# A change to a kernel

A Trainium2 kernel in Tile. Each change is traced through the code before it is run; then its result is given, and at the end why.

## The inputs

From the reference program:

~~~python
D_MODEL = 1024
BATCH = 1
SEQ = 1024
DEPTH = 1
ATT_HEADS = 8
HEAD_DIM = 64
D_ATT = ATT_HEADS * HEAD_DIM
Q_BLOCK = 128
ATT_SCALE = HEAD_DIM ** -0.5
FORGET_BIAS_MEAN = 2.0
D_CONV = 256
CONV_WIDTH = 31
POOL_WINDOWS = (2, 4, 8, 16)
N_POOL = len(POOL_WINDOWS)
POOL_GROUP = 64
D_POOL = N_POOL * POOL_GROUP
D_MIX = D_ATT + D_CONV + D_POOL
D_IN = 3 * D_ATT + ATT_HEADS + 2 * D_CONV + D_POOL
D_FF = 2816
FFN_CONV_WIDTH = 3
EPS = 1e-6
NEG = -1e30
kernel_name = 'hybrid_fox_conformer_pool_block'
_drawn_inputs = setup_inputs
def setup_inputs(seed: int = 0) -> dict:
    key = jax.random.key(seed)
    ks = jax.random.split(key, 20)
    f32 = jnp.float32
    L = DEPTH
    def nrm(k, shape, scale):
        return jax.random.normal(k, shape, f32) * scale
    return {
        'x': nrm(ks[0], (BATCH, SEQ, D_MODEL), 1.0),
        'norm1_g': 1.0 + nrm(ks[1], (L, D_MODEL), 0.02),
        'w_in': nrm(ks[2], (L, D_MODEL, D_IN), D_MODEL ** -0.5),
        'b_f': FORGET_BIAS_MEAN + nrm(ks[3], (L, ATT_HEADS), 0.5),
        'q_norm_g': 1.0 + nrm(ks[4], (L, HEAD_DIM), 0.02),
        'k_norm_g': 1.0 + nrm(ks[5], (L, HEAD_DIM), 0.02),
        'conv_dw_w': nrm(ks[6], (L, CONV_WIDTH, D_CONV), CONV_WIDTH ** -0.5),
        'conv_dw_b': nrm(ks[7], (L, D_CONV), 0.02),
        'conv_ln_g': 1.0 + nrm(ks[8], (L, D_CONV), 0.02),
        'conv_ln_b': nrm(ks[9], (L, D_CONV), 0.02),
        'conv_pw_w': nrm(ks[10], (L, D_CONV, D_CONV), D_CONV ** -0.5),
        'pool_w': nrm(ks[11], (L, N_POOL, POOL_GROUP, POOL_GROUP), POOL_GROUP ** -0.5),
        'pool_scale': 1.0 + nrm(ks[12], (L, D_POOL), 0.1),
        'w_out': nrm(ks[13], (L, D_MIX, D_MODEL), D_MIX ** -0.5),
        'norm2_g': 1.0 + nrm(ks[14], (L, D_MODEL), 0.02),
        'w_up': nrm(ks[15], (L, D_MODEL, 2 * D_FF), D_MODEL ** -0.5),
        'ffn_dw_w': nrm(ks[16], (L, FFN_CONV_WIDTH, 2 * D_FF), FFN_CONV_WIDTH ** -0.5),
        'w_down': nrm(ks[17], (L, D_FF, D_MODEL), D_FF ** -0.5),
    }
def setup_inputs(seed=0):
    import zlib
    import numpy as np
    out = dict(_drawn_inputs(seed))
    spreads = {}
    factors = {'norm1_g': 3.933,
     'q_norm_g': 8.0,
     'k_norm_g': 8.0,
     'conv_dw_b': 4.931,
     'conv_ln_g': 26.554,
     'conv_ln_b': 24.68,
     'norm2_g': 4.339}
    for name, (base, spread) in spreads.items():
        noise = np.random.default_rng([zlib.crc32(name.encode()), seed]).standard_normal(out[name].shape)
        drawn = base * np.exp(spread * noise) if base else spread * noise
        out[name] = __import__('jax').numpy.asarray(drawn.astype(out[name].dtype))
    for name, factor in factors.items():
        out[name] = (out[name] * factor).astype(out[name].dtype)
    return out
~~~

## The kernel

This version passes the check below. Parts that the changes do not touch are left out, as marked.

~~~python
from contextlib import ExitStack
import concourse.bass as bass
import concourse.tile as tile
from concourse import mybir
from concourse.masks import make_identity
from concourse._compat import with_exitstack
F32 = mybir.dt.float32
F32R = mybir.dt.float32r
BF16 = mybir.dt.bfloat16
AF = mybir.ActivationFunctionType
ALU = mybir.AluOpType
AX = mybir.AxisListType
PSUM = bass.MemoryType.PSUM
P = 128
S = 1024
D = 1024
NT = S // P
KT = D // P
H = 8
DH = 64
D_IN = 2312
C_V, C_A, C_B, C_P = 1024, 1544, 1800, 2056
D_FF = 2816
NF = D_FF // P
CW = 31
PAD = CW - 1
EPS = 1e-6
BIG = 1e30
PC_G1, PC_CB, PC_LG, PC_LB, PC_PS = 0, 8, 10, 12, 14
PC_QG, PC_KG, PC_DW, PC_FW, PC_BF = 16, 17, 18, 80, 212
PC_N = 220
@with_exitstack
def tile_hybrid_block(ctx: ExitStack, tc: tile.TileContext, x: bass.AP, xT: bass.AP, prm: bass.AP,
                      g2: bass.AP, w_in: bass.AP, conv_pw: bass.AP, pool_w: bass.AP, w_out: bass.AP,
                      w_up: bass.AP, w_down: bass.AP, out: bass.AP):
    nc = tc.nc
    left = dict(side="left")
    right = dict(side="right")
    def split(dst_hi, dst_lo, src, lo=None):
        nc.scalar.copy(out=dst_hi, in_=src)
        (lo or nc.vector).tensor_tensor(out=dst_lo, in0=src, in1=dst_hi.bitcast(F32), op=ALU.subtract)
    def mm3(ps, a_hi, a_lo, b_hi, b_lo, first, last, more=False):
        nc.tensor.matmul(ps, a_hi, b_hi, start=first, stop=False, skip_group_check=more)
        nc.tensor.matmul(ps, a_hi, b_lo, start=False, stop=False, skip_group_check=more)
        nc.tensor.matmul(ps, a_lo, b_hi, start=False, stop=last, skip_group_check=more)
    const = ctx.enter_context(tc.tile_pool(name="const", bufs=1, **left))
    mxa = ctx.enter_context(tc.tile_pool(name="mxa", bufs=2, **left))
    ctx.enter_context(tc.tile_pool(name="edge", bufs=1, **right)).tile([P, 8], F32, name="edge")
    s8 = ctx.enter_context(tc.tile_pool(name="s8", bufs=6, **right))
    par = const.tile([P, PC_N], F32, name="par")
    nc.sync.dma_start(out=par, in_=prm)
    def pc(col):
        return par[:, col:col + 1]
    ident = const.tile([P, P], F32, name="ident")
    make_identity(nc, ident)
    sel = const.tile([64, H], F32R, name="sel")
    nc.vector.tensor_tensor(out=sel, in0=ident[0:64, 0:8], in1=ident[0:64, 32:40], op=ALU.add)
    ident_b = const.tile([P, P], BF16, name="ident_b")
    nc.vector.tensor_copy(out=ident_b, in_=ident)
    mask_b = const.tile([P, P], BF16, name="mask_b")
    nc.gpsimd.memset(mask_b, 0.0)
    nc.gpsimd.affine_select(out=mask_b, in_=mask_b, pattern=[[-1, P]], compare_op=ALU.is_ge, fill=BIG, base=0,
                            channel_multiplier=1)
    nhalf = const.tile([P, H], F32, name="nhalf")
    nc.vector.memset(nhalf, -0.5)
    nqg = const.tile([P, 1], F32, name="nqg")
    nc.vector.tensor_scalar(out=nqg, in0=pc(PC_QG), scalar1=-(DH ** -0.5), scalar2=None, op0=ALU.mult)
    def rsqrt(dst, ss, n, cols):
        nc.gpsimd.tensor_scalar(out=dst, in0=ss, scalar1=1.0 / n, scalar2=EPS, op0=ALU.mult, op1=ALU.add)
        nc.gpsimd.tensor_tensor(out=dst, in0=dst, in1=nhalf[:, 0:cols], op=ALU.pow)
    cum_ctx = ExitStack()
    cumx = cum_ctx.enter_context(tc.tile_pool(name="cump", bufs=1, **right)).tile([64, S], F32R, name="cumx")
    rstd = const.tile([P, NT], F32, name="rstd")
    pa = ExitStack()
    hp = pa.enter_context(tc.tile_pool(name="hp", bufs=1, **left))
    wp = pa.enter_context(tc.tile_pool(name="wp", bufs=16, **left))
    tp_ = pa.enter_context(tc.tile_pool(name="tp_", bufs=3, **left))
    pa2 = ExitStack()
    rp = pa2.enter_context(tc.tile_pool(name="rp", bufs=5, **right))
    sp = pa2.enter_context(tc.tile_pool(name="sp", bufs=2, **right))
    psS_ctx = ExitStack()
    psS = psS_ctx.enter_context(tc.tile_pool(name="psS", bufs=2, space=PSUM))
    pmm = pa.enter_context(tc.tile_pool(name="pmm", bufs=4, space=PSUM))
    ptp = pa.enter_context(tc.tile_pool(name="ptp", bufs=2, space=PSUM))
    def raw(shape, name):
        t = rp.tile([P, 1056], F32, name=name, tag="raw")
        return t[0:shape[0], 0:shape[1]]
    def mmps():
        return pmm.tile([P, 512], F32, name="mm", tag="mm")
    def tpps():
        return ptp.tile([P, 512], F32, name="tp", tag="tp")
    hT = [[hp.tile([P, S], F32R, name=f"h{p}_{k}") for k in range(KT)] for p in "hl"]
    hhi, hlo = hT
    def load_xT(k):
        xr = raw((P, S), "xr")
        if k > 0:
            nc.sync.dma_start(out=xr, in_=xT[k * P:(k + 1) * P, :])
        for half in range(2):
            sl = slice(half * 512, half * 512 + 512)
            if k == 0:
                nc.sync.dma_start(out=xr[:, sl], in_=xT[0:P, sl])
            nc.scalar.activation(out=hhi[k][:, sl], in_=xr[:, sl], func=AF.Copy, scale=pc(PC_G1 + k))
            nc.vector.scalar_tensor_tensor(out=hlo[k][:, sl], in0=xr[:, sl], scalar=pc(PC_G1 + k),
                                           in1=hhi[k][:, sl].bitcast(F32), op0=ALU.mult, op1=ALU.subtract)
    wt = {}
    def load_w(k, c0, widths, lo=None):
        n = sum(widths)
        wr = raw((P, n), "wr")
        nc.sync.dma_start(out=wr, in_=w_in[k * P:(k + 1) * P, c0:c0 + n])
        o = 0
        for w in widths:
            t = wp.tile([P, 2, 272], F32R, name="w", tag="w")
            split(t[:, 0, 0:w], t[:, 1, 0:w], wr[:, o:o + w], lo)
            wt[(c0 + o, k)] = t
            o += w
    mcp = [mxa.tile([P, 4, 512], F32, name=f"mcp{g}", tag="mx") for g in range(2)]
    u = s8.tile([P, 2, 1056], F32, name="u", tag="s8")
    acc = s8.tile([P, 2, 1056], F32, name="acc", tag="s8")
    vv = [s8.tile([P, 2112], F32, name=f"v{i}", tag="s8")[:, 0:2048].rearrange("p (t c) -> p t c", t=NT)
          for i in range(2)]
    rb = s8.tile([P, 2112], F32, name="rb", tag="s8")[:, 0:S]
    put = s8.tile([P, 2, 1056], F32, name="pu", tag="s8")
    xst = [v.rearrange("p t c -> p (t c)")[:, a * D:(a + 1) * D] for v in vv for a in range(2)]
    pd = sp.tile([P, 2, 16], F32, name="pd", bufs=1)
    pw_hl = sp.tile([P, 2, 2, P], F32R, name="pw_hl", bufs=1)
    cw_hl = sp.tile([P, 2, 2, 256], F32R, name="cw_hl", bufs=1)
    fgt = sp.tile([P, NT, H], F32, name="fgt", bufs=1)
    nc.vector.memset(u[:, :, 0:PAD], 0.0)
    feats = [("b", 0), ("a", 0), ("b", 1), ("a", 1), ("p", 0), ("p", 1)]
    c_of = {"a": C_A, "b": C_B, "p": C_P}
    def feat_mm(ps, f, k, half):
        kind, i = f
        t = wt[(c_of[kind], k)]
        sl = slice(half * 512, half * 512 + 512)
        ws = slice(i * P, (i + 1) * P)
        mm3(ps, t[:, 0, ws], t[:, 1, ws], hhi[k][:, sl], hlo[k][:, sl], k == 0, k == KT - 1)
    def feat_evac(pss, f, half):
        kind, i = f
        sl = slice(half * 512, half * 512 + 512)
        if kind == "b":
            ub = u[:, i, PAD + half * 512:PAD + half * 512 + 512]
            nc.vector.tensor_tensor(out=ub, in0=pss, in1=rb[:, sl], op=ALU.mult)
            nc.scalar.activation(out=ub, in_=ub, func=AF.Sigmoid)
        if kind == "a":
            ua = u[:, i, PAD + half * 512:PAD + half * 512 + 512]
            ar = raw((P, 512), "ar")
            nc.vector.tensor_tensor(out=ar, in0=pss, in1=rb[:, sl], op=ALU.mult)
            nc.gpsimd.tensor_tensor(out=ua, in0=ar, in1=ua, op=ALU.mult)
        else:
            nc.vector.tensor_tensor(out=pu[i][:, 16 + half * 512:528 + half * 512], in0=pss, in1=rb[:, sl],
                                    op=ALU.mult)
    def x_stats(t):
        xt = xst[t % 4]
        nc.sync.dma_start(out=xt, in_=x[t * P:(t + 1) * P, :])
        nc.scalar.activation(out=xt, in_=xt, func=AF.Square, accum_out=ssq[:, t:t + 1])
    ones = sp.tile([P, P], F32, name="ones", bufs=1)
    nc.vector.memset(ones, 1.0)
    ssq = sp.tile([P, NT], F32, name="ssq", bufs=1)
    pu = []
    def row_bcast(half):
        ts = slice(half * 4, half * 4 + 4)
        rsqrt(rstd[:, ts], ssq[:, ts], D, 4)
        dg = acc[:, half, 0:512]
        for j in range(4):
            nc.vector.tensor_scalar(out=dg[:, j * P:(j + 1) * P], in0=ident,
                                    scalar1=rstd[:, half * 4 + j:half * 4 + j + 1], scalar2=None, op0=ALU.mult)
        ps = tpps()
        nc.tensor.matmul(ps, ones, dg, start=True, stop=True)
        nc.vector.tensor_copy(out=rb[:, half * 512:half * 512 + 512], in_=ps)
    def pool_work():
        pos = sp.tile([P, 16], F32, name="pos", bufs=1)
        nc.gpsimd.iota(pos, pattern=[[1, 16]], base=1, channel_multiplier=0,
                       allow_small_or_imprecise_dtypes=True)
        invw = sp.tile([P, 2], F32, name="invw", bufs=1)
        for g, w in enumerate((2, 4, 8, 16)):
            rows = slice((g % 2) * 64, (g % 2) * 64 + 64)
            nc.vector.tensor_scalar(out=pd[rows, g // 2, :], in0=pos[rows], scalar1=float(w), scalar2=None,
                                    op0=ALU.min)
            nc.vector.memset(invw[rows, g // 2:g // 2 + 1], 1.0 / w)
        nc.vector.reciprocal(out=pd, in_=pd)
        for i in range(2):
            cur = pu[i]
            for s in range(2 if i == 0 else 4):
                sh = 1 << s
                last = s == (1 if i == 0 else 3)
                nxt = raw((P, 1056), "pn")
                nc.vector.memset(nxt[:, 0:16], 0.0)
                rows = slice(64, P) if last else slice(0, P)
                nc.vector.tensor_tensor(out=nxt[rows, 16:16 + S], in0=cur[rows, 16:16 + S],
                                        in1=cur[rows, 16 - sh:16 - sh + S], op=ALU.add)
                if last:
                    nc.vector.tensor_copy(out=nxt[0:64, 16:16 + S], in_=cur[0:64, 16:16 + S])
                cur = nxt
                yield
            ui = pu[i][:, 16:16 + S]
            m16 = sp.tile([P, 16], F32, name="m16")
            nc.vector.tensor_tensor(out=m16, in0=cur[:, 16:32], in1=pd[:, i, :], op=ALU.mult)
            nc.vector.tensor_tensor(out=m16, in0=m16, in1=ui[:, 0:16], op=ALU.subtract)
            d = raw((P, S), "d")
            nc.vector.scalar_tensor_tensor(out=d, in0=cur[:, 16:16 + S], scalar=invw[:, i:i + 1], in1=ui,
                                           op0=ALU.mult, op1=ALU.subtract)
            nc.vector.tensor_copy(out=d[:, 0:16], in_=m16)
            yield
            for half in range(2):
                dhl = sp.tile([P, 2, 512], F32R, name="dhl", tag="shl")
                split(dhl[:, 0], dhl[:, 1], d[:, half * 512:half * 512 + 512])
                ps = tpps()
                mm3(ps, pw_hl[:, 0, i, :], pw_hl[:, 1, i, :], dhl[:, 0], dhl[:, 1], True, True)
                nc.vector.tensor_scalar(out=mcp[half][:, 2 + i, :], in0=ps, scalar1=pc(PC_PS + i), scalar2=None,
                                        op0=ALU.mult)
                yield
    def taps(c):
        for half in range(2):
            o = half * 512
            a = acc[:, c, o:o + 512]
            nc.vector.tensor_scalar(out=a, in0=u[:, c, o:o + 512], scalar1=pc(PC_DW + c * CW),
                                    scalar2=pc(PC_CB + c), op0=ALU.mult, op1=ALU.add)
            yield
            for j in range(1, CW):
                nc.vector.scalar_tensor_tensor(out=a, in0=u[:, c, o + j:o + j + 512],
                                               scalar=pc(PC_DW + c * CW + j), in1=a, op0=ALU.mult, op1=ALU.add)
                yield
    def conv_tail(half):
        o = half * 512
        yt = raw((P, S), "y").rearrange("p (t c) -> p t c", t=4)
        for t in range(4):
            ps = tpps()
            for c in range(2):
                nc.tensor.transpose(out=ps[:, c * P:(c + 1) * P], in_=acc[:, c, o + t * P:o + (t + 1) * P],
                                    identity=ident)
            st = sp.tile([P, 6], F32, name="st")
            nc.vector.bn_stats(out=st, in_=ps[:, 0:256])
            mv = sp.tile([P, 2], F32, name="mv")
            nc.vector.bn_aggr(out=mv, in_=st)
            rs = sp.tile([P, 1], F32, name="rs")
            rsqrt(rs, mv[:, 1:2], 1.0, 1)
            nc.vector.tensor_scalar(out=yt[:, t, :], in0=ps[:, 0:256], scalar1=mv[:, 0:1], scalar2=rs, op0=ALU.subtract,
                                    op1=ALU.mult)
            yield
        shl = []
        for c in range(2):
            ps = tpps()
            for t in range(4):
                nc.tensor.transpose(out=ps[:, t * P:(t + 1) * P], in_=yt[:, t, c * P:(c + 1) * P], identity=ident)
            sf = raw((P, 512), "sf")
            nc.scalar.activation(out=sf, in_=ps, func=AF.Silu, scale=pc(PC_LG + c), bias=pc(PC_LB + c))
            s_ = sp.tile([P, 2, 512], F32R, name="s_", tag="shl")
            split(s_[:, 0], s_[:, 1], sf)
            shl.append(s_)
            yield
        for n in range(2):
            ps = tpps()
            for c in range(2):
                mm3(ps, cw_hl[:, 0, c, n * P:(n + 1) * P], cw_hl[:, 1, c, n * P:(n + 1) * P],
                    shl[c][:, 0], shl[c][:, 1], c == 0, c == 1)
            nc.vector.tensor_copy(out=mcp[half][:, n, :], in_=ps)
            yield
    def side_work():
        yield from taps(0)
        yield from taps(1)
        yield from conv_tail(0)
        yield from conv_tail(1)
        yield from pool_work()
    bg = side_work()
    def step(n):
        for _ in range(n):
            next(bg, None)
    early, late = feats[:2], feats[2:]
    fps = {(f, half): mmps() if f[0] == "a" else psS.tile([P, 512], F32, name="s", tag="s")
           for f in early for half in range(2)}
    for k in range(KT):
        load_w(k, C_A, (256, 256))
        load_xT(k)
        for f in early:
            for half in range(2):
                feat_mm(fps[f, half], f, k, half)
    for t in range(NT):
        x_stats(t)
    for k in range(KT):
        load_w(k, C_P, (256,), nc.gpsimd)
    pu += [put[:, i, :] for i in range(2)]
    for i in range(2):
        nc.vector.memset(pu[i][:, 0:16], 0.0)
    for half in range(2):
        row_bcast(half)
    for f in early:
        for half in range(2):
            feat_evac(fps[f, half], f, half)
    for f in late:
        for half in range(2):
            ps = mmps()
            for k in range(KT):
                feat_mm(ps, f, k, half)
            feat_evac(ps, f, half)
            step(7)
    cwr = raw((P, 512), "cwr").rearrange("p (c n) -> p c n", c=2)
    nc.sync.dma_start(out=cwr, in_=conv_pw.rearrange("(c p) n -> p c n", p=P))
    split(cw_hl[:, 0], cw_hl[:, 1], cwr)
    pwr = raw((P, 256), "pwr").rearrange("p (c n) -> p c n", c=2)
    nc.vector.memset(pwr, 0.0)
    for g in range(4):
        ps_ = slice((g % 2) * 64, (g % 2) * 64 + 64)
        nc.sync.dma_start(out=pwr[ps_, g // 2, (g % 2) * 64:(g % 2) * 64 + 64], in_=pool_w[g])
    split(pw_hl[:, 0], pw_hl[:, 1], pwr)
    tok_chunks = [(C_V, 256), (C_V + 256, 264), (0, 256), (512, 256), (256, 256), (768, 256)]
    qk = {}
    def tok_mm(c0, w, t):
        ps = mmps()
        ts = slice(t * P, (t + 1) * P)
        for k in range(KT):
            w_ = wt[(c0, k)]
            mm3(ps[:, 0:w], hhi[k][:, ts], hlo[k][:, ts], w_[:, 0, 0:w], w_[:, 1, 0:w], k == 0, k == KT - 1)
        return ps
    def gate_cumsum():
        fz = sp.tile([P, NT * H], F32, name="fz", bufs=1)
        z = fgt.rearrange("p t h -> p (t h)")
        nc.vector.scalar_tensor_tensor(out=fz, in0=z, scalar=-1.0, in1=z, op0=ALU.mult, op1=ALU.max)
        nc.scalar.activation(out=fz, in_=fz, func=AF.Exp, scale=-1.0)
        nc.vector.tensor_scalar(out=fz, in0=fz, scalar1=1.0, scalar2=None, op0=ALU.add)
        nc.scalar.activation(out=fz, in_=fz, func=AF.Ln)
        nc.vector.scalar_tensor_tensor(out=fz, in0=z, scalar=0.0, in1=fz, op0=ALU.min, op1=ALU.subtract)
        lf = raw((H, S), "lf")
        for half in range(2):
            ps = tpps()
            for j in range(4):
                t = half * 4 + j
                nc.tensor.transpose(out=ps[0:H, j * P:(j + 1) * P], in_=fz[:, t * H:(t + 1) * H], identity=ident)
            nc.vector.tensor_copy(out=lf[:, half * 512:half * 512 + 512], in_=ps[0:H, :])
        cum = raw((H, S), "cum")
        nc.vector.tensor_tensor_scan(out=cum, data0=lf, data1=lf, initial=0.0, op0=ALU.add, op1=ALU.min)
        nc.vector.memset(cumx.bitcast(F32), 0.0)
        nc.vector.tensor_copy(out=cumx[0:H], in_=cum)
        nc.vector.tensor_tensor(out=cumx[32:32 + H], in0=cum, in1=cumx[0:H].bitcast(F32), op=ALU.subtract)
    qkT = {}
    qkp_ctx = ExitStack()
    rows = [slice(0, 64), slice(64, 128)]
    def prep_pair(pr, bank):
        ch, off = pr // 2, (pr % 2) * P
        tl = []
        for e in range(2):
            tl.append([qkp.tile([P, S], F32R, name=n, tag=n) for n in ("qT", "kh", "kl")])
            qkT[2 * pr + e] = tl[e]
        for src in range(2):
            for half in range(2):
                ps = bank()
                sl = slice(half * 512, half * 512 + 512)
                for j in range(4):
                    nc.tensor.transpose(out=ps[:, j * P:(j + 1) * P],
                                        in_=qk[src, ch][:, half * 4 + j, off:off + P], identity=ident)
                for e in range(2):
                    r, o = rows[e], rows[1 - e]
                    qT, kh, kl = tl[e]
                    hi, lo, gain = (qT, qT, nqg[r]) if src == 0 else (kh, kl, par[r, PC_KG:PC_KG + 1])
                    ro = o if src == 0 else r
                    nc.scalar.activation(out=hi[r, sl], in_=ps[r, :], func=AF.Copy, scale=gain)
                    nc.vector.scalar_tensor_tensor(out=lo[ro, sl], in0=ps[r, :], scalar=gain,
                                                   in1=hi[r, sl].bitcast(F32), op0=ALU.mult, op1=ALU.subtract)
                    if src == 1:
                        for t in (kh, kl):
                            nc.sync.dma_start(out=t[o, sl].bitcast(F32), in_=t[r, sl].bitcast(F32))
                yield
    for k in range(KT):
        load_w(k, C_V, (256, 264), nc.gpsimd)
    for ci, (c0, w) in enumerate(tok_chunks):
        if ci >= 2:
            dst = s8.tile([P, 2112], F32, name="qk", tag="s8")[:, 0:2048].rearrange("p (t c) -> p t c", t=NT)
            qk[ci % 2, (ci - 2) // 2] = dst
        if ci == 4:
            for _ in bg:
                pass
            pa2.close()
            qkp = qkp_ctx.enter_context(tc.tile_pool(name="qkp", bufs=3, **right))
            bg = prep_pair(0, tpps)
        for t in range(NT):
            ps = tok_mm(c0, w, t)
            if ci + 2 < len(tok_chunks):
                load_w(t, tok_chunks[ci + 2][0], (256,), nc.gpsimd)
            if ci < 2:
                nc.scalar.activation(out=vv[ci][:, t, :], in_=ps[:, 0:256], func=AF.Copy, scale=rstd[:, t:t + 1])
                if ci == 1:
                    nc.vector.scalar_tensor_tensor(out=fgt[:, t, :], in0=ps[:, 256:264],
                                                   scalar=rstd[:, t:t + 1],
                                                   in1=par[:, PC_BF:PC_BF + H], op0=ALU.mult, op1=ALU.add)
                step(3)
            else:
                sq = tp_.tile([P, DH], F32, name="sq")
                ss = tp_.tile([P, 4], F32, name="ss")
                for e in range(4):
                    nc.scalar.activation(out=sq, in_=ps[:, e * DH:(e + 1) * DH], func=AF.Square,
                                         scale=rstd[:, t:t + 1], accum_out=ss[:, e:e + 1])
                rsqrt(ss, ss, DH, 4)
                nc.gpsimd.tensor_scalar(out=ss, in0=ss, scalar1=rstd[:, t:t + 1], scalar2=None, op0=ALU.mult)
                nc.vector.tensor_tensor(out=dst[:, t, :].rearrange("p (h d) -> p h d", d=DH),
                                        in0=ps[:, 0:256].rearrange("p (h d) -> p h d", d=DH),
                                        in1=ss[:, :, None].broadcast_to([P, 4, DH]), op=ALU.mult)
                step(3 if ci < 4 else 1)
        if ci == 1:
            gate_cumsum()
    for _ in bg:
        pass
    pa.close()
    mxb = ctx.enter_context(tc.tile_pool(name="mxb", bufs=4, **left))
    matt = [mxb.tile([P, 4, 512], F32, name=f"matt{g}", tag="mx") for g in range(2)]
    pb = ExitStack()
    bp = pb.enter_context(tc.tile_pool(name="bp", bufs=2, **left))
    psT = pb.enter_context(tc.tile_pool(name="psT", bufs=3, space=PSUM))
    psX = pb.enter_context(tc.tile_pool(name="psX", bufs=1, space=PSUM))
    psF = pb.enter_context(tc.tile_pool(name="psF", bufs=2, space=PSUM))
    def xbank():
        return psX.tile([P, 512], F32, name="px", tag="px")
    def fbank():
        return psF.tile([P, 512], F32, name="f", tag="f")
    hd = {}
    def prep_head(h):
        vhl = bp.tile([P, NT, P], F32R, name="vhl")
        src = vv[h // 4][:, :, (h % 4) * DH:(h % 4) * DH + DH]
        split(vhl[:, :, 0:DH], vhl[:, :, DH:P], src, nc.gpsimd)
        ck = bp.tile([P, S], F32, name="ck")
        for half in range(2):
            ps = fbank()
            sl = slice(half * 512, half * 512 + 512)
            nc.tensor.matmul(ps, sel[:, h:h + 1].broadcast_to([64, P]), cumx[:, sl], start=True, stop=True)
            nc.scalar.copy(out=ck[:, sl], in_=ps)
        hd[h] = (vhl, ck)
    pr_t = {}
    def scores(h, g):
        qT, kh, kl = qkT[h]
        vhl, ck = hd[h]
        for i in (2 * g, 2 * g + 1):
            n = (i + 1) * P
            pt = bp.tile([P, 256 * (g + 1)], F32, name=f"p{g}", bufs=2)
            m = bp.tile([P, 2], F32, name="m", bufs=8)
            init = 3e38
            for c0 in range(0, n, 512):
                c1 = min(n, c0 + 512)
                ps = psS.tile([P, 512], F32, name="s", tag="s")
                for b, part in enumerate((kh, kl)):
                    nc.tensor.matmul(ps[:, 0:c1 - c0], qT[:, i * P:(i + 1) * P], part[:, c0:c1], start=b == 0,
                                     stop=b == 1 and c1 < n)
                if c1 == n:
                    nc.tensor.matmul(ps[:, n - P - c0:n - c0], ident_b, mask_b, start=False, stop=True)
                mc = m[:, c0 // 512:c0 // 512 + 1]
                nc.vector.tensor_tensor_reduce(out=pt[:, c0:c1], in0=ps[:, 0:c1 - c0], in1=ck[:, c0:c1], scale=1.0,
                                               scalar=init, op0=ALU.add, op1=ALU.min, accum_out=mc)
                init = mc
            l = bp.tile([P, 2], F32, name="l", bufs=8)
            nc.scalar.activation(out=pt[:, 0:n], in_=pt[:, 0:n], func=AF.Exp, scale=-1.0, bias=init,
                                 accum_out=l[:, 0:1])
            nc.vector.reciprocal(out=l[:, 1:2], in_=l[:, 0:1])
            nc.gpsimd.tensor_tensor(out=pt[:, 0:n], in0=pt[:, 0:n], in1=l[:, 1:2].broadcast_to([P, n]), op=ALU.mult)
            pr_t[h, i] = pt
    def values(h, g):
        vhl, ck = hd[h]
        p0, p1 = pr_t[h, 2 * g], pr_t[h, 2 * g + 1]
        po = xbank()
        for jj in range(g + 1):
            ps = psT.tile([P, 512], F32, name="t", tag="t")
            j0, j1 = 2 * jj, 2 * jj + 1
            srcs = [(p0, j0), (p1, j0), (p1, j1)] if jj == g else [(p0, j0), (p1, j0), (p0, j1), (p1, j1)]
            for a, (p, j) in enumerate(srcs):
                nc.tensor.transpose(out=ps[:, a * P:(a + 1) * P], in_=p[:, j * P:(j + 1) * P], identity=ident)
            n = len(srcs) * P
            pt = bp.tile([P, 2, 512], F32R, name="pt", bufs=4)
            split(pt[:, 0, 0:n], pt[:, 1, 0:n], ps[:, 0:n])
            c = 512 - n if jj == g else 0
            for b in range(2):
                if jj == 0 and b == 1:
                    pt0 = pt
                else:
                    nc.tensor.matmul(po[:, 0:256], vhl[:, j0, :], pt[:, b, 0:256], start=jj + b == 0, stop=False)
                nc.tensor.matmul(po[:, c:256], vhl[:, j1, :], pt[:, b, 256:n], start=False, stop=False)
        nc.tensor.matmul(po[:, 0:256], vhl[:, 0, :], pt0[:, 1, 0:256], start=False, stop=True)
        r = slice((h % 2) * 64, (h % 2) * 64 + 64)
        tmp = bp.tile([P, 256], F32, name="at")
        nc.scalar.copy(out=tmp[r, :], in_=po[64:128, 0:256])
        o = (g % 2) * 256
        nc.vector.tensor_tensor(out=matt[g // 2][r, h // 2, o:o + 256], in0=po[0:64, 0:256], in1=tmp[r, :], op=ALU.add)
    x2 = [None] * 4
    wo = {}
    def load_wo(half, k0, pool, bufs=2):
        sl = slice(half * 512, half * 512 + 512)
        for a in range(2):
            t = s8.tile([P, 2112], F32R, name="wo", tag="s8")[:, 0:2048].rearrange("p (k a n) -> p k a n", k=2, a=2)
            for b in range(2):
                k = k0 + 2 * a + b
                wr = pool.tile([P, 512], F32, name="wor", bufs=bufs)
                nc.sync.dma_start(out=wr, in_=w_out[k * P:(k + 1) * P, sl])
                split(t[:, b, 0], t[:, b, 1], wr, nc.gpsimd)
                wo[k, half] = t[:, b]
    def x2_slice(t, half):
        return x2[t // 2][:, (t % 2) * D + half * 512:(t % 2) * D + half * 512 + 512]
    def mix_mm(ps, m, half, k0):
        for n in range(4):
            w = wo[k0 + n, half]
            mm3(ps, m[:, 0, n, :], m[:, 1, n, :], w[:, 0], w[:, 1], n == 0, n == 3)
    def mix_out(g, half):
        for t in range(4 * g, 4 * g + 4):
            m = bp.tile([P, 2, 4, P], F32R, name="ms", bufs=1)
            o = (t % 4) * P
            split(m[:, 0], m[:, 1], mcp[g][:, :, o:o + P], nc.gpsimd)
            xr = bp.tile([P, 512], F32, name="wor")
            sl = slice(half * 512, half * 512 + 512)
            nc.sync.dma_start(out=xr, in_=x[t * P:(t + 1) * P, sl])
            ps = fbank()
            mix_mm(ps, m, half, 4)
            nc.vector.tensor_tensor(out=x2_slice(t, half), in0=ps, in1=xr, op=ALU.add)
            yield
    def mix_work():
        x2[0] = mxb.tile([P, 2048], F32, name="x2", tag="mx")
        x2[1] = mxb.tile([P, 2048], F32, name="x2", tag="mx")
        load_wo(0, 4, bp)
        yield from mix_out(0, 0)
        while not prep_done[0]:
            yield
        load_wo(1, 4, bp)
        yield from mix_out(0, 1)
        x2[2] = mxa.tile([P, 2048], F32, name="x2", tag="mx")
        x2[3] = s8.tile([P, 2112], F32, name="x2s", tag="s8")[:, 0:2048]
        yield from mix_out(1, 0)
        load_wo(0, 0, bp)
        yield from mix_out(1, 1)
    prep_done = [False]
    fill = mix_work()
    stages = [(h, g) for h in range(H) for g in (3, 0, 2, 1)]
    LOOK = 3
    prep_head(0)
    for st in stages[:LOOK]:
        scores(*st)
    pp = None
    for n, (h, g) in enumerate(stages):
        if n % 4 == 0 and h + 1 < H:
            prep_head(h + 1)
        if n + LOOK < len(stages):
            scores(*stages[n + LOOK])
        if n % 8 == 1 and h + 2 < H:
            pp = prep_pair(h // 2 + 1, fbank)
        if pp is not None:
            next(pp, None)
            prep_done[0] |= h == 5 and n % 8 == 7
        values(h, g)
        if n >= 4 and (n % 2 == 0 or prep_done[0]):
            next(fill, None)
    for _ in fill:
        pass
    pb.close()
    psS_ctx.close()
    qkp_ctx.close()
    cum_ctx.close()
    mlp = ExitStack()
    hp2 = mlp.enter_context(tc.tile_pool(name="hp2", bufs=8, **left))
    wx = mlp.enter_context(tc.tile_pool(name="wx", bufs=1, **left))
    ps_ctx = ExitStack()
    psE = ps_ctx.enter_context(tc.tile_pool(name="psE", bufs=1, space=PSUM))
    pcx = ExitStack()
    cp = pcx.enter_context(tc.tile_pool(name="cp", bufs=2, **left))
    psC = pcx.enter_context(tc.tile_pool(name="psC", bufs=2, space=PSUM))
    psD = pcx.enter_context(tc.tile_pool(name="psD", bufs=2, space=PSUM))
    x2d = tc.dram_tile([NT, P, D], F32, name="x2d")
    gd = tc.dram_tile([NF, P, S], F32, name="gd")
    def slot(pool, tag, name, dtype=F32):
        n = 2112 if tag == "s8" else 2048
        return pool.tile([P, n], dtype, name=name, tag=tag)[:, 0:2048].rearrange("p (q n) -> p q n", q=4)
    def hx(name, dtype=F32):
        return slot(hp2, "hx", name, dtype)
    hq = {q: hx(f"h{q}") for q in ("11", "21")}
    T = {q: (hx(f"t{q}h", F32R), hx(f"t{q}l", F32R)) for q in ("11", "21")}
    hq.update({q: hx(f"h{q}") for q in ("2", "3")})
    T["22"] = (slot(s8, "s8", "t22h", F32R), slot(mxa, "mx", "t22l", F32R))
    g2b = cp.tile([P, D], F32, name="g2b", bufs=1)
    nc.sync.dma_start(out=g2b, in_=g2)
    ms = {}
    def mix_att(t, half):
        g, o = t // 4, (t % 4) * P
        if half == 0:
            ms[t] = cp.tile([P, 2, 4, P], F32R, name="ms", bufs=3)
            split(ms[t][:, 0], ms[t][:, 1], matt[g][:, :, o:o + P])
        ps = psC.tile([P, 512], F32, name="c", tag="c")
        mix_mm(ps, ms[t], half, 0)
        xs = x2_slice(t, half)
        nc.vector.tensor_tensor(out=xs, in0=ps, in1=xs, op=ALU.add)
    raws, hl = {}, {}
    def load_up(f):
        raws[f] = slot(wx, "wx", "wur")
        nc.sync.dma_start(out=raws[f], in_=w_up[f].rearrange("p q k n -> p q (k n)"))
    def split_raw(f):
        hi = slot(mxb, "mx", "wuh", F32R)
        lo = slot(mxb, "mx", "wul", F32R)
        split(hi[:, 0:3], lo[:, 0:3], raws[f][:, 0:3])
        hl[f] = [(hi, lo)]
    def sub(out, a, b):
        nc.vector.tensor_tensor(out=out, in0=a, in1=b, op=ALU.subtract)
    ws = {}
    def add_sums(f, s):
        r = raws[f]
        ws[f] = s
        nc.vector.tensor_tensor(out=s[:, 0], in0=r[:, 3], in1=r[:, 2], op=ALU.add)
        sub(s[:, 1], s[:, 0], r[:, 0])
        sub(s[:, 2], r[:, 0], r[:, 3])
        sub(s[:, 3], r[:, 1], s[:, 1])
    def prod(ps, side, i, q, first, last):
        (hi, lo), (th, tl) = side, T[q]
        for k in range(4):
            ks = slice(k * P, k * P + P)
            mm3(ps, hi[:, i, ks], lo[:, i, ks], th[:, k], tl[:, k], first and k == 0, last and k == 3, True)
    def psum(f):
        pool = psE if f % 2 == 0 else psO
        return [pool.tile([P, 512], F32, name=n, tag=n) for n in ("b1", "b2", "b3")]
    def h2T(t):
        xh = cp.tile([P, D], F32, name="xh")
        xs = x2[t // 2][:, (t % 2) * D:(t % 2) * D + D]
        nc.gpsimd.dma_start(out=x2d[t], in_=xs)
        ss = cp.tile([P, 1], F32, name="ss2")
# ... lines 613 to 615 left out
        ts = slice((t % 4) * P, (t % 4) * P + P)
        pq = []
        for q in range(2):
            ps = psD.tile([P, 512], F32, name="d", tag="d")
# ... lines 620 to 637 left out
    SKEW = 2
# ... lines 639 to 660 left out
    ep = mlp.enter_context(tc.tile_pool(name="ep", bufs=4, **left))
    psO = ps_ctx.enter_context(tc.tile_pool(name="psO", bufs=1, space=PSUM))
    def ex(name, dtype=F32):
        return slot(ep, "ep", name, dtype)
    def split_sums(f):
        hi, lo = ex("wsh", F32R), ex("wsl", F32R)
        split(hi, lo, ws[f])
        hl[f].append((hi, lo))
    def taps3(ac, us, e, f):
        w0 = PC_FW + (e * NF + f) * 3
        nc.scalar.activation(out=ac, in_=us, func=AF.Copy, scale=pc(w0 + 2))
        for j in (1, 2):
            nc.vector.scalar_tensor_tensor(out=ac[:, j:S], in0=us[:, 0:S - j], scalar=pc(w0 + 2 - j), in1=ac[:, j:S],
                                           op0=ALU.mult, op1=ALU.add)
# ... lines 675 to 682 left out
        nc.scalar.copy(out=ug[:, h0], in_=b1)
# ... lines 684 to 696 left out
        nc.scalar.copy(out=ug[:, h1], in_=b1)
        prod(b3, sums, 0, "1", True, True)
        nc.scalar.copy(out=uv[:, h1], in_=b3)
# ... lines 700 to 713 left out
        nc.scalar.copy(out=uv[:, h0], in_=b1)
# ... lines 715 to 720 left out
    NH = NF // 2
    psX = mlp.enter_context(tc.tile_pool(name="psX", bufs=1, space=PSUM, reuse_waits="tile"))
    X = [psX.tile([P, 512], F32, name=f"x{t}") for t in range(4)]
    Y = [psX.tile([P, 512], F32, name=f"y{t}") for t in range(4)]
    halves = (slice(0, 512), slice(512, 1024))
    def ga(dst, q, n):
        f = n + NH * (q[1] == "2")
        nc.sync.dma_start(out=dst, in_=gd[f][:, halves[q[0] == "2"]])
    def wb(dst, q, n):
        f = n + NH * (q[0] == "2")
        nc.sync.dma_start(out=dst, in_=w_down[f * P:(f + 1) * P, halves[q[1] == "2"]])
    def raw4(n):
        return slot(*((wx, "wx") if n % 3 == 0 else (ep, "ep")), "dr")
    def packed(per, count, names):
        got = []
        for n in range(count):
            if n % per == 0:
                pool, tag = next(names)
                cur = slot(pool, tag, "res")
            w = 4 // per
            got.append(cur[:, (n % per) * w:(n % per) * w + w])
        return got
    homes = iter([(s8, "s8")] * 6 + [(hp2, "hx")] * 8 + [(mxa, "mx")] * 2 + [(ep, "ep")] * 2)
    def load_acc(th, dh):
        t = slot(*next(homes), "acc")
        for j in range(4):
            nc.sync.dma_start(out=t[:, j], in_=x2d[th * 4 + j][:, halves[dh]])
        return t
    def add_to(acc, banks):
        for t in range(4):
            with tc.high_priority():
                nc.vector.tensor_tensor(out=acc[:, t], in0=acc[:, t], in1=banks[t], op=ALU.add)
    def store(acc, th, dh):
        for t in range(4):
            nc.gpsimd.dma_start(out=out[(th * 4 + t) * P:(th * 4 + t + 1) * P, halves[dh]], in_=acc[:, t])
    def step_mm(banks, h, i, first, last):
        hi, lo = h
        for t in range(4):
            ts = slice(t * P, t * P + P)
            mm3(banks[t], hi[:, i, ts], lo[:, i, ts], hi[:, i + 1], lo[:, i + 1], first, last, True)
    def hilo():
        return slot(mxb, "mx", "dh", F32R), slot(mxb, "mx", "dl", F32R)
    raw_t, st, ab, a11, res_q = {}, [], [], [], []
    def load_res(count):
        for _ in range(min(count, len(res_q))):
            f, *a = res_q.pop(0)
            f(*a)
# ... lines 768 to 808 left out
    steps = [(p, n) for p in "abc" for n in range(NH)] + [("d", n) for n in range(0, NH, 2)]
# ... lines 810 to 860 left out
_INS = ["x", "xT", "prm", "g2", "w_in", "conv_pw", "pool_w", "w_out", "w_up", "w_down"]
_OUTS = [((1024, 1024), "float32")]
def _layout(i):
    import numpy as np
    def cols(a):
        return np.asarray(a).reshape(-1, P).T
    x = np.asarray(i["x"])[0]
    prm = np.concatenate([
        cols(i["norm1_g"][0]), cols(i["conv_dw_b"][0]), cols(i["conv_ln_g"][0]), cols(i["conv_ln_b"][0]),
        cols(i["pool_scale"][0]),
        cols(np.tile(np.asarray(i["q_norm_g"][0]), 2)), cols(np.tile(np.asarray(i["k_norm_g"][0]), 2)),
        np.asarray(i["conv_dw_w"][0]).reshape(CW, 2, P).transpose(2, 1, 0).reshape(P, 2 * CW),
        np.asarray(i["ffn_dw_w"][0]).reshape(3, 2 * NF, P).transpose(2, 1, 0).reshape(P, 6 * NF),
        np.tile(np.asarray(i["b_f"][0])[None], (P, 1)),
    ], axis=1)
    return {
# ... lines 877 to 879 left out
        "g2": np.tile(np.asarray(i["norm2_g"][0])[None], (P, 1)),
# ... lines 881 to 888 left out
def kernel(**inputs):
# ... lines 890 to 896 left out
    arrays, args = {}, []
    for name in _INS:
        a = _np.ascontiguousarray(laid[name])
        arrays[f"in_{name}_dram"] = a
        args.append(nc.dram_tensor(f"in_{name}_dram", a.shape, _mybir.dt.from_np(a.dtype), kind="ExternalInput").ap())
    for i, (shape, dtype) in enumerate(_OUTS):
        dt = _mybir.dt.from_np(_np.dtype(dtype))
        args.append(nc.dram_tensor(f"out_{i}_dram", shape, dt, kind="ExternalOutput").ap())
# ... lines 905 to 910 left out
~~~

## The check

Each version is built for the chip and then run in the instruction-level simulator with its race detector on. The run must end, and the outputs must be finite and agree with the reference within bounds. A version can fail by a data race, a semaphore race, a deadlock, NaN or inf, wrong values, a read of memory that it has not written, or a refusal by the build. The simulator fills memory that was never written with NaN and refuses most reads of bytes that still belong to an earlier tile. Tile gives a tile its slot at its first write; tiles of one tag take their slots in the order in which the code first writes them, while other ready work may be reordered; a deadlock over slots is found when the kernel is built.

## Change 1, to the kernel above

~~~diff
--- before.py
+++ after.py
@@ -53,8 +53,6 @@
         return par[:, col:col + 1]
     ident = const.tile([P, P], F32, name="ident")
     make_identity(nc, ident)
-    sel = const.tile([64, H], F32R, name="sel")
-    nc.vector.tensor_tensor(out=sel, in0=ident[0:64, 0:8], in1=ident[0:64, 32:40], op=ALU.add)
     ident_b = const.tile([P, P], BF16, name="ident_b")
     nc.vector.tensor_copy(out=ident_b, in_=ident)
     mask_b = const.tile([P, P], BF16, name="mask_b")
@@ -68,12 +66,11 @@
     def rsqrt(dst, ss, n, cols):
         nc.gpsimd.tensor_scalar(out=dst, in0=ss, scalar1=1.0 / n, scalar2=EPS, op0=ALU.mult, op1=ALU.add)
         nc.gpsimd.tensor_tensor(out=dst, in0=dst, in1=nhalf[:, 0:cols], op=ALU.pow)
-    cum_ctx = ExitStack()
-    cumx = cum_ctx.enter_context(tc.tile_pool(name="cump", bufs=1, **right)).tile([64, S], F32R, name="cumx")
+    cumd = tc.dram_tile([H, S], F32, name="cumd")
     rstd = const.tile([P, NT], F32, name="rstd")
     pa = ExitStack()
     hp = pa.enter_context(tc.tile_pool(name="hp", bufs=1, **left))
-    wp = pa.enter_context(tc.tile_pool(name="wp", bufs=16, **left))
+    wp = pa.enter_context(tc.tile_pool(name="wp", bufs=8, **left))
     tp_ = pa.enter_context(tc.tile_pool(name="tp_", bufs=3, **left))
     pa2 = ExitStack()
     rp = pa2.enter_context(tc.tile_pool(name="rp", bufs=5, **right))
@@ -103,16 +100,21 @@
             nc.vector.scalar_tensor_tensor(out=hlo[k][:, sl], in0=xr[:, sl], scalar=pc(PC_G1 + k),
                                            in1=hhi[k][:, sl].bitcast(F32), op0=ALU.mult, op1=ALU.subtract)
     wt = {}
-    def load_w(k, c0, widths, lo=None):
-        n = sum(widths)
-        wr = raw((P, n), "wr")
-        nc.sync.dma_start(out=wr, in_=w_in[k * P:(k + 1) * P, c0:c0 + n])
-        o = 0
-        for w in widths:
-            t = wp.tile([P, 2, 272], F32R, name="w", tag="w")
-            split(t[:, 0, 0:w], t[:, 1, 0:w], wr[:, o:o + w], lo)
-            wt[(c0 + o, k)] = t
-            o += w
+    def w_tile():
+        return wp.tile([P, 4, 272], F32R, name="w", tag="w")
+    def load_wide(c0, k, lo=None):
+        wr = raw((P, 512), "wr")
+        nc.sync.dma_start(out=wr, in_=w_in[k * P:(k + 1) * P, c0:c0 + 512])
+        t = w_tile().rearrange("p a b -> p (a b)")
+        wt[c0, k] = t[:, 0:512], t[:, 544:1056]
+        split(*wt[c0, k], wr, lo)
+    def load_two(c0, w, m, lo=None):
+        wr = raw((P, 2 * w), "wr").rearrange("p (k n) -> p k n", k=2)
+        nc.sync.dma_start(out=wr, in_=w_in[2 * m * P:2 * (m + 1) * P, c0:c0 + w].rearrange("(k p) n -> p k n", p=P))
+        t = w_tile()
+        split(t[:, 0:2, 0:w], t[:, 2:4, 0:w], wr, lo)
+        for j in range(2):
+            wt[c0, 2 * m + j] = t[:, j, 0:w], t[:, 2 + j, 0:w]
     mcp = [mxa.tile([P, 4, 512], F32, name=f"mcp{g}", tag="mx") for g in range(2)]
     u = s8.tile([P, 2, 1056], F32, name="u", tag="s8")
     acc = s8.tile([P, 2, 1056], F32, name="acc", tag="s8")
@@ -127,13 +129,14 @@
     fgt = sp.tile([P, NT, H], F32, name="fgt", bufs=1)
     nc.vector.memset(u[:, :, 0:PAD], 0.0)
     feats = [("b", 0), ("a", 0), ("b", 1), ("a", 1), ("p", 0), ("p", 1)]
-    c_of = {"a": C_A, "b": C_B, "p": C_P}
+    c_of = {"a": (C_A, 0), "b": (C_A, 256), "p": (C_P, 0)}
     def feat_mm(ps, f, k, half):
         kind, i = f
-        t = wt[(c_of[kind], k)]
+        c0, o = c_of[kind]
+        hi, lo = wt[c0, k]
         sl = slice(half * 512, half * 512 + 512)
-        ws = slice(i * P, (i + 1) * P)
-        mm3(ps, t[:, 0, ws], t[:, 1, ws], hhi[k][:, sl], hlo[k][:, sl], k == 0, k == KT - 1)
+        ws = slice(o + i * P, o + (i + 1) * P)
+        mm3(ps, hi[:, ws], lo[:, ws], hhi[k][:, sl], hlo[k][:, sl], k == 0, k == KT - 1)
     def feat_evac(pss, f, half):
         kind, i = f
         sl = slice(half * 512, half * 512 + 512)
@@ -269,15 +272,15 @@
     fps = {(f, half): mmps() if f[0] == "a" else psS.tile([P, 512], F32, name="s", tag="s")
            for f in early for half in range(2)}
     for k in range(KT):
-        load_w(k, C_A, (256, 256))
+        load_wide(C_A, k)
         load_xT(k)
         for f in early:
             for half in range(2):
                 feat_mm(fps[f, half], f, k, half)
     for t in range(NT):
         x_stats(t)
-    for k in range(KT):
-        load_w(k, C_P, (256,), nc.gpsimd)
+    for m in range(4):
+        load_two(C_P, 256, m, nc.gpsimd)
     pu += [put[:, i, :] for i in range(2)]
     for i in range(2):
         nc.vector.memset(pu[i][:, 0:16], 0.0)
@@ -302,15 +305,7 @@
         ps_ = slice((g % 2) * 64, (g % 2) * 64 + 64)
         nc.sync.dma_start(out=pwr[ps_, g // 2, (g % 2) * 64:(g % 2) * 64 + 64], in_=pool_w[g])
     split(pw_hl[:, 0], pw_hl[:, 1], pwr)
-    tok_chunks = [(C_V, 256), (C_V + 256, 264), (0, 256), (512, 256), (256, 256), (768, 256)]
     qk = {}
-    def tok_mm(c0, w, t):
-        ps = mmps()
-        ts = slice(t * P, (t + 1) * P)
-        for k in range(KT):
-            w_ = wt[(c0, k)]
-            mm3(ps[:, 0:w], hhi[k][:, ts], hlo[k][:, ts], w_[:, 0, 0:w], w_[:, 1, 0:w], k == 0, k == KT - 1)
-        return ps
     def gate_cumsum():
         fz = sp.tile([P, NT * H], F32, name="fz", bufs=1)
         z = fgt.rearrange("p t h -> p (t h)")
@@ -328,14 +323,12 @@
             nc.vector.tensor_copy(out=lf[:, half * 512:half * 512 + 512], in_=ps[0:H, :])
         cum = raw((H, S), "cum")
         nc.vector.tensor_tensor_scan(out=cum, data0=lf, data1=lf, initial=0.0, op0=ALU.add, op1=ALU.min)
-        nc.vector.memset(cumx.bitcast(F32), 0.0)
-        nc.vector.tensor_copy(out=cumx[0:H], in_=cum)
-        nc.vector.tensor_tensor(out=cumx[32:32 + H], in0=cum, in1=cumx[0:H].bitcast(F32), op=ALU.subtract)
+        nc.sync.dma_start(out=cumd, in_=cum)
     qkT = {}
     qkp_ctx = ExitStack()
     rows = [slice(0, 64), slice(64, 128)]
     def prep_pair(pr, bank):
-        ch, off = pr // 2, (pr % 2) * P
+        off = pr * P
         tl = []
         for e in range(2):
             tl.append([qkp.tile([P, S], F32R, name=n, tag=n) for n in ("qT", "kh", "kl")])
@@ -346,7 +339,7 @@
                 sl = slice(half * 512, half * 512 + 512)
                 for j in range(4):
                     nc.tensor.transpose(out=ps[:, j * P:(j + 1) * P],
-                                        in_=qk[src, ch][:, half * 4 + j, off:off + P], identity=ident)
+                                        in_=qk[src, half][:, j, off:off + P], identity=ident)
                 for e in range(2):
                     r, o = rows[e], rows[1 - e]
                     qT, kh, kl = tl[e]
@@ -359,43 +352,63 @@
                         for t in (kh, kl):
                             nc.sync.dma_start(out=t[o, sl].bitcast(F32), in_=t[r, sl].bitcast(F32))
                 yield
-    for k in range(KT):
-        load_w(k, C_V, (256, 264), nc.gpsimd)
-    for ci, (c0, w) in enumerate(tok_chunks):
-        if ci >= 2:
-            dst = s8.tile([P, 2112], F32, name="qk", tag="s8")[:, 0:2048].rearrange("p (t c) -> p t c", t=NT)
-            qk[ci % 2, (ci - 2) // 2] = dst
-        if ci == 4:
-            for _ in bg:
-                pass
-            pa2.close()
-            qkp = qkp_ctx.enter_context(tc.tile_pool(name="qkp", bufs=3, **right))
-            bg = prep_pair(0, tpps)
+    def values_in(c0, w, n, then, steps):
         for t in range(NT):
-            ps = tok_mm(c0, w, t)
-            if ci + 2 < len(tok_chunks):
-                load_w(t, tok_chunks[ci + 2][0], (256,), nc.gpsimd)
-            if ci < 2:
-                nc.scalar.activation(out=vv[ci][:, t, :], in_=ps[:, 0:256], func=AF.Copy, scale=rstd[:, t:t + 1])
-                if ci == 1:
-                    nc.vector.scalar_tensor_tensor(out=fgt[:, t, :], in0=ps[:, 256:264],
-                                                   scalar=rstd[:, t:t + 1],
-                                                   in1=par[:, PC_BF:PC_BF + H], op0=ALU.mult, op1=ALU.add)
-                step(3)
-            else:
-                sq = tp_.tile([P, DH], F32, name="sq")
-                ss = tp_.tile([P, 4], F32, name="ss")
-                for e in range(4):
-                    nc.scalar.activation(out=sq, in_=ps[:, e * DH:(e + 1) * DH], func=AF.Square,
-                                         scale=rstd[:, t:t + 1], accum_out=ss[:, e:e + 1])
-                rsqrt(ss, ss, DH, 4)
+            ps = mmps()
+            ts = slice(t * P, (t + 1) * P)
+            for k in range(KT):
+                hi, lo = wt[c0, k]
+                mm3(ps[:, 0:w], hhi[k][:, ts], hlo[k][:, ts], hi, lo, k == 0, k == KT - 1)
+            nc.scalar.activation(out=vv[n][:, t, :], in_=ps[:, 0:256], func=AF.Copy, scale=rstd[:, t:t + 1])
+            if w > 256:
+                nc.vector.scalar_tensor_tensor(out=fgt[:, t, :], in0=ps[:, 256:264], scalar=rstd[:, t:t + 1],
+                                               in1=par[:, PC_BF:PC_BF + H], op0=ALU.mult, op1=ALU.add)
+            step(steps)
+            if t == 2:
+                for m in then:
+                    m()
+    def heads_in(c0, src, then, steps):
+        for t0 in range(0, NT, 2):
+            if t0 % 4 == 0:
+                qk[src, t0 // 4] = s8.tile([P, 2112], F32, name="qk", tag="s8")[:, 0:2048].rearrange(
+                    "p (t c) -> p t c", t=4)
+            pss = [mmps() for _ in range(2)]
+            for k in range(KT):
+                for i in range(2):
+                    ts = slice((t0 + i) * P, (t0 + i + 1) * P)
+                    mm3(pss[i], hhi[k][:, ts], hlo[k][:, ts], *wt[c0, k], k == 0, k == KT - 1)
+            if t0 == NT - 2:
+                for m in then:
+                    m()
+            for i in range(2):
+                t = t0 + i
+                sq = tp_.tile([P, 512], F32, name="sq", bufs=2)
+                ss = tp_.tile([P, H], F32, name="ss")
+                nc.scalar.activation(out=sq, in_=pss[i], func=AF.Square, scale=rstd[:, t:t + 1])
+                nc.vector.tensor_reduce(out=ss, in_=sq.rearrange("p (h d) -> p h d", d=DH), op=ALU.add, axis=AX.X)
+                rsqrt(ss, ss, DH, H)
                 nc.gpsimd.tensor_scalar(out=ss, in0=ss, scalar1=rstd[:, t:t + 1], scalar2=None, op0=ALU.mult)
-                nc.vector.tensor_tensor(out=dst[:, t, :].rearrange("p (h d) -> p h d", d=DH),
-                                        in0=ps[:, 0:256].rearrange("p (h d) -> p h d", d=DH),
-                                        in1=ss[:, :, None].broadcast_to([P, 4, DH]), op=ALU.mult)
-                step(3 if ci < 4 else 1)
-        if ci == 1:
-            gate_cumsum()
+                nc.vector.tensor_tensor(out=qk[src, t // 4][:, t % 4, :].rearrange("p (h d) -> p h d", d=DH),
+                                        in0=pss[i].rearrange("p (h d) -> p h d", d=DH),
+                                        in1=ss[:, :, None].broadcast_to([P, H, DH]), op=ALU.mult)
+            step(steps)
+    def later(fn, n, *args):
+        return [lambda i=i: fn(*args[:-1], i, args[-1]) for i in range(n)]
+    for m in range(4):
+        load_two(C_V + 256, 264, m, nc.gpsimd)
+    values_in(C_V + 256, 264, 1, later(load_wide, 4, 0, nc.gpsimd), 4)
+    for k in range(4, KT):
+        load_wide(0, k, nc.gpsimd)
+    gate_cumsum()
+    heads_in(0, 0, later(load_wide, KT, 512, nc.gpsimd), 12)
+    heads_in(512, 1, later(load_two, 4, C_V, 256, nc.gpsimd), 4)
+    for _ in bg:
+        pass
+    pa2.close()
+    qkp = qkp_ctx.enter_context(tc.tile_pool(name="qkp", bufs=3, **right))
+    order_h = (4, 5, 6, 7, 0, 1, 2, 3)
+    bg = prep_pair(2, tpps)
+    values_in(C_V, 256, 0, [], 1)
     for _ in bg:
         pass
     pa.close()
@@ -416,11 +429,7 @@
         src = vv[h // 4][:, :, (h % 4) * DH:(h % 4) * DH + DH]
         split(vhl[:, :, 0:DH], vhl[:, :, DH:P], src, nc.gpsimd)
         ck = bp.tile([P, S], F32, name="ck")
-        for half in range(2):
-            ps = fbank()
-            sl = slice(half * 512, half * 512 + 512)
-            nc.tensor.matmul(ps, sel[:, h:h + 1].broadcast_to([64, P]), cumx[:, sl], start=True, stop=True)
-            nc.scalar.copy(out=ck[:, sl], in_=ps)
+        nc.sync.dma_start(out=ck, in_=cumd[h:h + 1, :].broadcast_to([P, S]))
         hd[h] = (vhl, ck)
     pr_t = {}
     def scores(h, g):
@@ -521,22 +530,23 @@
         yield from mix_out(1, 1)
     prep_done = [False]
     fill = mix_work()
-    stages = [(h, g) for h in range(H) for g in (3, 0, 2, 1)]
+    stages = [(h, g) for h in order_h for g in (3, 0, 2, 1)]
     LOOK = 3
-    prep_head(0)
+    prep_head(order_h[0])
     for st in stages[:LOOK]:
         scores(*st)
     pp = None
     for n, (h, g) in enumerate(stages):
-        if n % 4 == 0 and h + 1 < H:
-            prep_head(h + 1)
+        at = n // 4
+        if n % 4 == 0 and at + 1 < H:
+            prep_head(order_h[at + 1])
         if n + LOOK < len(stages):
             scores(*stages[n + LOOK])
-        if n % 8 == 1 and h + 2 < H:
-            pp = prep_pair(h // 2 + 1, fbank)
+        if n % 8 == 1 and at + 2 < H:
+            pp = prep_pair(order_h[at + 2] // 2, fbank)
         if pp is not None:
             next(pp, None)
-            prep_done[0] |= h == 5 and n % 8 == 7
+            prep_done[0] |= at == 5 and n % 8 == 7
         values(h, g)
         if n >= 4 and (n % 2 == 0 or prep_done[0]):
             next(fill, None)
@@ -545,7 +555,6 @@
     pb.close()
     psS_ctx.close()
     qkp_ctx.close()
-    cum_ctx.close()
     mlp = ExitStack()
     hp2 = mlp.enter_context(tc.tile_pool(name="hp2", bufs=8, **left))
     wx = mlp.enter_context(tc.tile_pool(name="wx", bufs=1, **left))
~~~

### Trace

1. Hunks in order.
 - `sel` is removed.
 - `cumx` and its pool give way to the DRAM tile `cumd`. `wp` goes from 16 tiles of [P,2,272] to 8 of [P,4,272].
 - `load_w` becomes `load_wide` and `load_two`, with `wt` entries as (hi, lo) pairs. `c_of` holds (base, offset).
 - `gate_cumsum` ends in a DMA to `cumd`.
 - `prep_pair` uses `off = pr * P` and `qk[src, half]`.
 - The token loop becomes `values_in` and `heads_in`. `sq` becomes 512 wide, with a `tensor_reduce`.
 - `prep_head` fills `ck` by a broadcast DMA.
 - Heads run in `order_h` 4..7, 0..3, and `cum_ctx.close()` goes.
 - `mix_work`, `load_wo`, `mix_out` and the pools `s8` and `psF` are untouched.

2. Are the weight slices right? `load_wide(C_A, k)` reads columns 1544..2055. Offset 0 is "a" and offset 256 is 1800 = `C_B`. The tile has 4*272 = 1088 words per partition, so hi 0:512 and lo 544:1056 are disjoint and inside. `load_two` with w=264 gives [P,2,264] inside 272, and its raw tile uses 528 of 1056. `later(load_wide, 4, 0, nc.gpsimd)` calls `load_wide(0, i, nc.gpsimd)`, and `later(load_two, 4, C_V, 256, nc.gpsimd)` calls `load_two(C_V, 256, i, nc.gpsimd)`. Both match the signatures.

3. Does `wp` run out? Per slot 4*272*4 = 4352 bytes, and eight make 34816, as 16*2176 did. C_A holds 8; the 4 of C_P enter as the late a/b matmuls free them. C_P 4 plus C_V+256 4 is 8, then four wide loads replace C_P, and k=4..7 replace the C_V+256 ones. Each later batch is traced after the last matmul of the batch it replaces. No cycle arises here.

4. Is `cumd` written before it is read? `nc.sync.dma_start(out=cumd, in_=cum)` is traced in `gate_cumsum`, long before `prep_head`, whose read of `cumd[h:h+1, :]` is a tracked dependency. The source may repeat in a broadcast. `ck` is filled with the full fp32 sum, the value that hi+lo formed before.

5. Is the new norm arithmetic legal? `sq` is written by ScalarE from one PSUM bank, and `tensor_reduce` over [P,8,64] gives [P,8]. `nhalf` has 8 columns, enough for `rsqrt(ss, ss, DH, H)`. The output multiply has one PSUM input. GpSimd touches only SBUF.

6. Count of `s8` slots (6) in the first phase: u, acc, v0, v1, rb, put. `qk[0,0]` takes rb's. `qk[0,1]` is first written at t0=4 with 56+32+24 = 112 side steps traced, while u needs 124 (4*31). The missing twelve come in the `step(12)` right after and need neither `qk[0,1]` nor a bank of `pmm`, so they can be issued first. `qk[1,0]` comes at step 136, when the last `acc` transpose (step 136) has been traced. `qk[1,1]` comes at step 144 and needs put, last read at step 150. t=4 and t=5 hold two `pmm` banks, t=6 and t=7 use the other two, and pool work uses `ptp`, raw and `shl`. The steps up to 152 do not depend on the waiting write. This phase drains.

7. What holds `s8` when attention starts? v0, v1 and four `qk` tiles: all six. Previously a `qk` pair covered two head pairs and died after `prep_pair(1)`, traced at n=1..4. Now every `prep_pair` reads all four tiles, `in_=qk[src, half][:, j, off:off + P]`.

8. When do they die now? `prep_pair(2)` precedes the loop. At n=1 `order_h[2] // 2` = 3 (traced n=1..4); at n=9 it is 0 (n=9..12); at n=17 it is 1 (n=17..20). So no `qk` tile is released before pair 1's transposes. v1 (heads 4..7) is released after `prep_head(7)`, traced at n=8. v0 needs `prep_head(3)`, n=24.

9. Who asks for slots earlier? At n=4 the first `next(fill, None)` runs `load_wo(0, 4, bp)`, which takes two `s8` tiles: W1 (k=4,5) and W2 (k=6,7). W1 can wait for v1: `prep_head(7)` needs a `vhl` slot freed by head 5, and pairs 2 and 3 are already prepared, so v1 does come free. W2 then needs either a `qk` tile or v0.

10. Can `prep_pair(0)` and `prep_pair(1)` run while W2 waits? They use `fbank`, tag "f", bufs=2. The fill calls at n=4, 6 and 8 trace `mix_out(0, 0)` for t=0, 1 and 2, each with `ps = fbank()`, all before `prep_pair(0)`'s first `fbank` at n=9.
 - t=0: `mix_mm(ps, m, half, 4)` starts with W1's k=4,5, takes a bank, then stops at k=6, which is W2.
 - t=1: its `m` is `name="ms", bufs=1`, held by t=0 until that group ends. Its bank cannot be first written.
 - `prep_pair(0)`: its "f" tiles come after t=1's and t=2's in code order, and tiles of one tag are first written in that order. They wait on t=1, hence on W2.

11. Is there another way out for W2? v0 needs `prep_head` of heads 0..3. With `vhl` at bufs=2, head 2's tile waits for `values(0, ...)`, which needs `scores(0, ...)`, which reads `qkT[0]` from `prep_pair(0)`. That is the same cycle. Reordering ready work does not help, since every member waits on another: W2 → qk or v0 → `prep_pair(0)` → tag "f" order → mix t=1 → `ms` → mix t=0 → W2.

12. Would a guard hold the first `load_wo` back? `while not prep_done[0]: yield` stands after `mix_out(0, 0)`, so it guards only the later loads. Nothing delays the first.

13. Space: `cumx` frees 4096 bytes; `sq` grows from 768 to 4096 bytes. Growth is small and no overflow is indicated.

14. Weighing: indices, DRAM handoff and operands close. The slot cycle of steps 7 to 11 rests on printed lines and the per-tag write order, and it comes up while the schedule is being made, before any value is computed. The forecast is a deadlock over slots, found at build.

Verdict before the run: it deadlocks (chance of passing: 7 in 100).

### Result

The version deadlocked.

~~~text
DeadlockException: Deadlock detected!
Tile wur_5202 (needed by I-5203, InstDMACopy from kernel.py::593) is waiting for a slot of tag 'wx' of pool 'wx' (bufs=1); all of that tag's slots are held by wur_4646.
Tile ms_2769 (needed by I-2770, InstTensorCopy from kernel.py::40) is waiting for a slot of tag 'ms' (without tag= or offset=, a tile's tag is its name) of pool 'bp' (bufs=1); all of that tag's slots are held by ms_2644.
Tile wor_2647 (needed by I-2648, InstDMACopy from kernel.py::512) is waiting for a slot of tag 'wor' (without tag= or offset=, a tile's tag is its name) of pool 'bp' (bufs=2); all of that tag's slots are held by wor_2636, wor_2640.
Tile wo_2635 (needed by I-2638, InstTensorCopy from kernel.py::40) is waiting for a slot of tag 's8' of pool 's8' (bufs=6); all of that tag's slots are held by qk_1017, qk_1174, qk_1485, qk_1687, v0_134, wo_2626.
Tile ck_3696 (needed by I-3697, InstDMACopy from kernel.py::432) is waiting for a slot of tag 'ck' (without tag= or offset=, a tile's tag is its name) of pool 'bp' (bufs=2); all of that tag's slots are held by ck_3164, ck_3418.
Tile vhl_3693 (needed by I-3694, InstTensorCopy from kernel.py::40) is waiting for a slot of tag 'vhl' (without tag= or offset=, a tile's tag is its name) of pool 'bp' (bufs=2); all of that tag's slots are held by vhl_3161, vhl_3415.
If the tiles on a line above must be live at the same time, raise bufs= for their tag or give some of them another tag.
  line 914, in kernel: with _tile.TileContext(nc, schedule_with_timeline_sim=True) as tc:
~~~

## Trying a fix

Steps 7 to 11 found this. `wo_2635` is W2: the six `s8` slots hold four `qk` tiles, `v0_134` and `wo_2626`, which is W1. `ms_2769` waits on `ms_2644`. The fill can start after pair 1's transposes, traced by n=20.

~~~diff
--- before.py
+++ after.py
@@ -549,5 +549,5 @@
             prep_done[0] |= at == 5 and n % 8 == 7
         values(h, g)
-        if n >= 4 and (n % 2 == 0 or prep_done[0]):
+        if n >= 20 and (n % 2 == 0 or prep_done[0]):
             next(fill, None)
     for _ in fill:
~~~

At n=20 the last `prep_pair` step precedes the first fill call, so no transpose queues behind a mix bank, and v1 and four `qk` slots can come free. Four `wo` tiles and `x2[3]` need five slots; the next load takes v0's slot or those of half 0. Later fill work drains after the loop with its pools open. The patch adds no space. Left-out feed-forward lines and values never yet checked remain the risk. Chance of passing: 84 in 100.

The patched version passed the check.

The run confirms that the slot cycle is gone, that the left-out lines raise no further fault, and that the values agree; the patched version was not run on a chip. The patch cures the fault. It gives up overlap: fill calls start at n=20 instead of n=4, and five of the sixteen `mix_out` tiles are traced after the loop, where the guard at n=4 leaves three. Cutting `qk` by channel half, as before the change, is another place to mend.

## Why change 1 failed

The deciding rule is in the check's description: tiles of one tag are first written in the order in which the code writes them. It binds both `s8` and the "f" banks, and it turns an early request into a wait that later transposes cannot pass. Before the change, a `qk` pair cut by channel half died after `prep_pair(1)`, traced at n=1..4, in time for the first `load_wo`.

On a chip. The build stops while the instructions are being ordered, so no program exists and nothing reaches a chip.

The trace in hindsight. Steps 7 to 11 decided it, and their count of the `s8` holders matches the message. `vhl_3693` and `ck_3696` are likely the head 2 wait of step 11. The trace did not list the `wor` wait, in which `xr` of mix t=0 queues behind the two raw tiles for W2, nor the `wur_5202` wait, which belongs to `load_up` in the feed-forward part. The "f" link of step 10 has no line in the message, but the patched version, which traces the fill behind every `prep_pair`, passes. Step 6's first phase is settled by the first result, since all four `qk` tiles got slots. Steps 3, 5 and 13, on `wp`, the norm arithmetic and space, hold in the patched version, which keeps those lines.

To carry over. When a kernel changes how a tile is cut (by token instead of by head group) or the order in which heads consume it, recount for each tile of a shared tag the last reader in trace order, and compare it with the first later request for that tag, including work queued between them on an ordered PSUM tag.
